# A change to a kernel

A Trainium2 kernel in raw Bass. Each change is traced through the code before it is run; then its result is given, and at the end why.

## The inputs

From the reference program:

~~~python
D_MODEL = 1024
BATCH = 1
SEQ = 1024
DEPTH = 2
GRID_W = 64
CTX_LEN = 256
CONV_WIDTH = 512
CONV_K = 3
N_HEADS = 8
N_KV_HEADS = 2
GROUP = N_HEADS // N_KV_HEADS
HEAD_DIM = 64
ATTN_WIDTH = N_HEADS * HEAD_DIM
KV_WIDTH = N_KV_HEADS * HEAD_DIM
WINDOW = 128
BLOCK = 128
ROPE_THETA = 10000.0
ROPE_FREQS = HEAD_DIM // 4
EPS = 1e-6
NEG = -1e30
IN_COLS = 4 * CONV_WIDTH + 2 * ATTN_WIDTH + 2 * KV_WIDTH + 2 * D_MODEL
kernel_name = "hybrid_conv_swa_dit_block"
_drawn_inputs = setup_inputs
def setup_inputs(seed: int = 0) -> dict:
    key = jax.random.key(seed)
    ks = jax.random.split(key, 14)
    nrm = jax.random.normal
    f32 = jnp.float32
    return {
        "x": nrm(ks[0], (BATCH, SEQ, D_MODEL), f32),
        "c": nrm(ks[1], (BATCH, D_MODEL), f32),
        "ctx": nrm(ks[2], (BATCH, CTX_LEN, D_MODEL), f32),
        "c_ctx": nrm(ks[3], (D_MODEL,), f32),
        "norm_w": 1.0 + 0.02 * nrm(ks[4], (DEPTH, D_MODEL), f32),
        "w_mod": nrm(ks[5], (DEPTH, D_MODEL, 3 * D_MODEL), f32) * (0.5 * D_MODEL ** -0.5),
        "b_mod": 0.01 * nrm(ks[6], (DEPTH, 3 * D_MODEL), f32),
        "w_in": nrm(ks[7], (DEPTH, D_MODEL, IN_COLS), f32) * D_MODEL ** -0.5,
        "conv_w": nrm(ks[8], (DEPTH, CONV_K, CONV_WIDTH), f32) * CONV_K ** -0.5,
        "w_a_out": nrm(ks[9], (DEPTH, CONV_WIDTH, D_MODEL), f32) * CONV_WIDTH ** -0.5,
        "w_b_out": nrm(ks[10], (DEPTH, ATTN_WIDTH, D_MODEL), f32) * ATTN_WIDTH ** -0.5,
        "attn_sink": 0.5 * nrm(ks[11], (DEPTH, N_HEADS), f32),
        "w_o": nrm(ks[12], (DEPTH, D_MODEL, D_MODEL), f32) * D_MODEL ** -0.5,
        "final_norm_w": 1.0 + 0.02 * nrm(ks[13], (D_MODEL,), f32),
    }
def setup_inputs(seed=0):
    import zlib
    import numpy as np
    out = dict(_drawn_inputs(seed))
    spreads = {}
    factors = {'ctx': 5.613, 'norm_w': 7.302, 'b_mod': 6.476, 'attn_sink': 8.0, 'final_norm_w': 2.742}
    for name, (base, spread) in spreads.items():
        noise = np.random.default_rng([zlib.crc32(name.encode()), seed]).standard_normal(out[name].shape)
        drawn = base * np.exp(spread * noise) if base else spread * noise
        out[name] = __import__('jax').numpy.asarray(drawn.astype(out[name].dtype))
    for name, factor in factors.items():
        out[name] = (out[name] * factor).astype(out[name].dtype)
    return out
~~~

## The kernel

This version passes the check below. Parts that the changes do not touch are left out, as marked.

~~~python
import concourse.bass as bass
import numpy as np
from concourse import mybir
from contextlib import ExitStack
F32 = mybir.dt.float32
F32R = mybir.dt.float32r
BF16 = mybir.dt.bfloat16
ACT = mybir.ActivationFunctionType
ALU = mybir.AluOpType
AX = mybir.AxisListType
D, SEQ, CTX, DEPTH, GRID_W = 1024, 1024, 256, 2, 64
CONV, CONV_K, HEADS, KV_HEADS, HD = 512, 3, 8, 2, 64
ATT, BLK, EPS, NEG = HEADS * HD, 128, 1e-6, -1e30
SCALE = HD ** -0.5
P = 128
KT = D // P
CT = CONV // P
PAIRS = HEADS // 2
TOK = SEQ + CTX
C_B, C_C, C_U, C_Z = 0, CONV, 2 * CONV, 3 * CONV
C_Q = 4 * CONV
C_K = C_Q + ATT
C_V = C_K + KV_HEADS * HD
C_ZB = C_V + KV_HEADS * HD
C_GA = C_ZB + ATT
C_GB = C_GA + D
IN_COLS = C_GB + D
CH = 512
X_PARTS = 4
MODS = 3 * KT
MG = 2 * P
SHIFT_SCALE = 2 * D // MG
class Stream:
    def __init__(self, name, tokens, key0):
        self.name, self.T, self.key0 = name, tokens, key0
        self.chunks = [(o, min(CH, tokens - o)) for o in range(0, tokens, CH)]
        self.nch = len(self.chunks)
        self.blocks = tokens // BLK
        self.lat = name == "lat"
    def key_tiles(self, b):
        own = [k for k in (b - 1, b, b + 1) if 0 <= k < self.blocks] if self.lat else []
        return own + [SEQ // BLK + k for k in range(CTX // BLK)]
    def rounds(self, b):
        t = self.key_tiles(b)
        return [t[n:n + 2] for n in range(0, len(t), 2)]
    def round_of(self, b):
        return sum(len(self.rounds(n)) for n in range(b))
LAT = Stream("lat", SEQ, 0)
CTXS = Stream("ctx", CTX, SEQ)
SIDE_TILES = 3
LEAD, FIRST = 4, 10
# ... lines 52 to 55 left out
    at = first
# ... lines 57 to 64 left out
def early(st, b):
    return b >= 2 and len(st.rounds(b - 2)) > 2
def late(st, b):
    return b >= 1 and len(st.rounds(b - 1)) <= 2
def slots_done(parts):
    return [(t, c) for part in parts for t, c, k in part if k == KT - 1]
BODY = {"kv": [1, 1], "attn": [1] * 4, "mixb": [2, 2], "conv": [1] * 4, "mixa": [1, 1, 2] * 2,
        "wout": [1, 1]}
START = {"att_done": 1, "mod_part": 1, "exp_done": 1, "m_done": 1, "pt_copied": 1, "pt_done": 2, "qk_done": 1,
         "tap_done": 1, "slot_read": 1, "av_done": 1, "gb_out": 16}
class Phase:
    def __init__(self, kind, st, layer, base, tile0, slot0, round0, av0):
        self.kind, self.st, self.layer, self.base = kind, st, layer, base
        self.tile0, self.slot0, self.round0, self.av0 = tile0, slot0, round0, av0
def mod_groups(ph):
    if ph.kind != "conv" or ph.layer > 0:
        return 0, 0, 0
    first, layer = (0, 1) if ph.st is LAT else (SHIFT_SCALE, 0)
    return (MODS * P // MG - first) // CT, first, layer
def lows(r):
    return r - r // 3, r // 3
def make_phases():
    order = [("load", CTXS, 0), ("stat", CTXS, 0), ("mod", None, 0)]
    for layer in range(DEPTH):
        last = layer == DEPTH - 1
        for st in (CTXS, LAT):
            order.append(("norm", st, layer))
            if last and st is CTXS:
                order.append(("stat", LAT, layer))
            order.append(("kv", st, layer))
            if last and st is CTXS:
                continue
            order += [(k, st, layer) for k in ("attn", "mixb", "conv", "mixa", "msplit")]
            if not last and st is CTXS:
                order += [("load", LAT, layer), ("stat", LAT, layer)]
            elif not last:
                order += [("mod", None, layer + 1), ("stat", CTXS, layer + 1)]
            order.append(("wout", st, layer))
    order.append(("final", LAT, DEPTH))
    count, out = {k: v for k, v in START.items() if k not in ("slot_read", "av_done", "gb_out")}, []
    tile = slot = rnd = av = 0
    for kind, st, layer in order:
        out.append(Phase(kind, st, layer, dict(count), tile, slot, rnd, av))
        n = st.nch if st else 0
        tiles = slots = rounds = avs = 0
        gain = {}
        if kind == "mod":
            gain = {"mod_done": 1}
            if layer == 0:
                gain.update({"row_ready": SHIFT_SCALE, "row_copied": SHIFT_SCALE,
                             "row_turned": SHIFT_SCALE, "modv_ready": 1})
        elif kind == "load":
            gain = {"xt_mm": 2 * st.blocks, "xt_copied": 2 * st.blocks}
        elif kind == "stat":
            gain = {"sum_done": n, "rms_ready": n, "rstd_ready": n}
        elif kind in ("norm", "final"):
            gain = {}
            if kind == "final":
                gain = {"sum_done": n, "rms_ready": n, "rstd_ready": n}
            else:
                gain.update({"hn_ready": KT * n, "hf_ready": KT * n, "hh_ready": KT * n, "hl_pool": lows(KT * n)[0],
                             "hl_dve": lows(KT * n)[1]})
                if st.lat:
                    gain["x_spilled"] = 16
        elif kind == "kv":
            tiles, slots, rounds = 2, 2 * n, n
# ... lines 131 to 166 left out
        if kind in ("kv", "attn") and st.lat:
# ... lines 168 to 176 left out
def hybrid_block(nc, x, c, ctx, c_ctx, norm_w, w_mod, b_mod, w_in, conv_w, w_a_out, w_b_out,
                 attn_sink, w_o, final_norm_w, cos_t, sin_t, out):
    phases, n_tiles, counters = make_phases()
    stack = ExitStack()
    with stack:
        def sb(name, shape, dt=F32):
            return stack.enter_context(nc.sbuf_tensor(name, shape, dt))
        def zone(*sets):
            made = {}
            for n, tensors in enumerate(sets):
                with ExitStack() as z:
                    for name, shape, dt in tensors:
                        if n == len(sets) - 1:
                            made[name] = sb(name, shape, dt)
                        else:
                            made[name] = z.enter_context(nc.sbuf_tensor(name, shape, dt))
            return made
# ... lines 194 to 197 left out
        ones = sb("ones", [P, P])
# ... lines 199 to 201 left out
        V_NW = 2 * KT
        V_BM = V_NW + DEPTH * KT
        V_CW = V_BM + DEPTH * MODS
        V_FN = V_CW + DEPTH * CONV_K * CT
        V_ALL = V_FN + KT
# ... lines 207 to 264 left out
        acc = {"lat": z4["acc_lat"], "ctx": acc_ctx}
# ... lines 266 to 269 left out
        x_keep = nc.dram_tensor("x_keep", (P, KT, SEQ), F32).ap()
        gb_keep = nc.dram_tensor("gb_keep", (KT, P, SEQ), F32).ap()
        pp = stack.enter_context(nc.psum_tensor("pp", [P, 2, CH], F32))
        pS = stack.enter_context(nc.psum_tensor("pS", [P, 3 * CH], F32))
        pT = stack.enter_context(nc.psum_tensor("pT", [P, 2, CH], F32))
        pO = stack.enter_context(nc.psum_tensor("pO", [P, CH], F32))
        def new_sem(name):
            return stack.enter_context(nc.semaphore(name))
        sem = {n: new_sem(n) for n in counters}
# ... lines 279 to 290 left out
        def count(i, per, first):
            if type(i) is int:
                return max(i * per + first, 0)
            assert first > 0
            return i * per + first
        def at(name, ph, more=0, i=0, per=0):
            return count(i, per, ph.base.get(name, 0) + more)
        def slots_at(ph, s, i=0, per=0):
            return count(i, per, ph.slot0 + s + 1)
        def bank(ph, s):
            return (ph.slot0 + s) % 2
        def reads_at(ph, s, i=0, per=0):
            return count(i, per // 2, (ph.slot0 + s) // 2 + 1 + START["slot_read"])
        def before(ph, kind, of):
            return sum(of(p) for p in phases[:phases.index(ph)] if p.kind == kind)
        def after(ph, kind, st):
            return next(p for p in phases[phases.index(ph):] if (p.kind, p.st) == (kind, st))
        def gb_used(ph):
            return before(ph, "attn", lambda p: PAIRS * p.st.nch)
        def av_turn(ph):
            r = ph.st.round_of(ph.st.blocks)
            assert r % 2 == 0 and ph.av0 % 2 == 0 and ph.slot0 % 2 == 0 and ph.tile0 % 2 == 0
            return r
        def x_made(ph):
            made = next(p for p in phases if (p.kind, p.st, p.layer) == ("wout", LAT, ph.layer - 1))
            return (made.slot0 + KT * made.st.nch) // 2 + START["slot_read"]
        def s_of(ph):
            return 0 if ph.st.lat else 1
        def by_pair(eng, turn):
            with eng.Fori(0, KV_HEADS) as g:
                with eng.Fori(0, PAIRS // KV_HEADS) as j:
                    turn(g * (PAIRS // KV_HEADS) + j, g)
        @block.sync
        def _(sp):
            def load_tile(ph, j, src, i=0, per=0):
                n = ph.tile0 + j
                sp.wait_ge(sem["w_lo"], count(i, per, n - 1))
                dst = raw[:, n % 2, :].rearrange("p (k n) -> p k n", k=src.shape[1])
                sp.dma_start(dst, src).then_inc(raw_in[n % 2], 16)
            place_reg = sp.alloc_register("place")
            def place(value, size):
                sp.reg_mov(place_reg, value * (4 * size))
                return value
            def cols(w, layer, col, n=P):
                if type(col) is not int:
                    place(col, 1)
                return w[layer][:, :, bass.ds(col, n)]
# ... lines 338 to 342 left out
                sp.dma_start(vec_rows[rows:rows + r.shape[0], :], r).then_inc(vec_in, 16)
                rows += r.shape[0]
            assert rows == V_ALL
            sp.dma_start(sink[:], attn_sink.rearrange("(a l) h -> a (l h)", a=1)
                         .to_broadcast([P, DEPTH * HEADS])).then_inc(tab_in, 16)
            sp.dma_start(cos_s[:], cos_t).then_inc(tab_in, 16)
            sp.dma_start(sin_s[:], sin_t).then_inc(tab_in, 16)
            for ph in phases:
                L, st = ph.layer, ph.st
                if ph.kind == "mod":
                    for g in range(SHIFT_SCALE if L == 0 else 0):
                        sp.wait_ge(sem["row_ready"], at("row_ready", ph, g - 3))
                        sp.dma_start(wm[:, g % 4], w_mod_v[L][:, :, g * MG:(g + 1) * MG])\
                            .then_inc(wm_in[g % 4], 16)
                elif ph.kind == "load":
                    src = (x[0] if st.lat else ctx[0]).rearrange("(b p) n -> b p n", p=P)
                    if st.lat:
                        for j in range(2):
                            load_tile(after(ph, "wout", CTXS), j, cols(w_o_v, L, j * P))
                    sp.wait_ge(vec_mm, 1)
                    sp.wait_ge(sem["y_lo"], at("y_lo", ph))
                    sp.wait_ge(sem["row_ready"], at("row_ready", ph))
                    for b in range(st.blocks):
                        if b == 1:
# ... lines 367 to 398 left out
                elif ph.kind == "conv":
                    G, g0, ML = mod_groups(ph)
                    with sp.Fori(0, CT) as i:
                        for j, col in enumerate((C_C, C_U, C_Z, C_B)):
# ... lines 403 to 406 left out
                            src = cols(w_mod_v, ML, i * (G * MG) + (g0 + q) * MG, MG)
                            sp.wait_ge(sem["row_ready"], at("row_ready", ph, q, i, G))
                            if q == 0:
                                for s in (-2, -1):
# ... lines 411 to 463 left out
            def low_part(n, i=0, per=0):
                pool.wait_ge(sem["w_hi"], count(i, per, n + 1))
                pool.wait_ge(sem["w_lo"], count(i, per, n))
                pool.tensor_tensor(wL[:, n % 2, :], raw[:, n % 2, :], wH[:, n % 2, :].bitcast(F32),
                                   ALU.subtract).then_inc(sem["w_lo"], 1)
            def rope_sin(ph, n, i=0, per=0):
                off, w = ph.st.chunks[n]
                pool.wait_ge(sem["rope_shuf"], at("rope_shuf", ph, n + 1, i, per))
                pool.tensor_tensor(rsh[:, 0:w], rsh[:, 0:w], sin_s[:, off:off + w], ALU.mult)\
                    .then_inc(sem["rope_sin"], 1)
# ... lines 474 to 495 left out
                    def pool_pair(i, g, ph=ph, st=st, n=n):
                        rope_sin(ph, 0, i, n)
                        low_part(ph.tile0 + 2, i, 4)
                        for c_ in range(1, n):
                            rope_sin(ph, c_, i, n)
                        for b, parts in enumerate(fills(st)):
                            for t, c_ in slots_done(parts):
                                if c_ == n - 1:
                                    low_part(ph.tile0 + 3 + t, i, 4)
# ... lines 505 to 514 left out
        def _(act):
            def high_part(ph, j, i=0):
                n, body = ph.tile0 + j + 2, BODY[ph.kind]
                if j >= 0:
                    act.wait_ge(sem["mm_done"],
                                slots_at(ph, sum(body[:j + 1]) * ph.st.nch - 1, i, sum(body) * ph.st.nch))
                act.wait_ge(raw_in[n % 2], count(i, len(body) // 2 * 16, 16 * (n // 2 + 1)))
                act.activation(wH[:, n % 2, :], raw[:, n % 2, :], ACT.Copy)\
                    .then_inc(sem["w_hi"], 1)
            def square(ph, r, k, c_, i=0, per=0):
                st = ph.st
                off, w = st.chunks[c_]
                act.wait_ge(sem["sq_added"], at("sq_added", ph, r - 1, i, per))
                act.activation(sq[:, r % 2, 0:w], x_st[st.name][:, k, off:off + w], ACT.Square)\
                    .then_inc(sem["sq_ready"], 1)
            act.preload_act_table(ACT.Exp)
            act.wait_ge(vec_ready, 1)
            act.activation(silu_t[:], vec[:, 0:2 * KT], ACT.Tanh, scale=0.5).then_inc(silu_tanh, 1)
            first_kv = next(p for p in phases if p.kind == "kv")
            for ph in phases:
                L, st, n = ph.layer, ph.st, ph.st.nch if ph.st else 0
                if ph.kind == "mod":
                    for g in range(SHIFT_SCALE if L == 0 else 0):
                        act.wait_ge(sem["row_ready"], at("row_ready", ph, g + 1))
                        act.wait_ge(sem["row_turned"], at("row_turned", ph, g - 1))
                        act.activation(mrow0[:, g % 2], pS[0:2, (g % 2) * CH:(g % 2) * CH + MG],
                                       ACT.Copy).then_inc(sem["row_copied"], 1)
                    if L == 0:
                        high_part(first_kv, -2)
                        high_part(first_kv, -1)
                elif ph.kind == "load":
                    for b in range(st.blocks):
                        act.wait_ge(sem["xt_copied"], at("xt_copied", ph, 2 * (b + 1)))
                        act.wait_ge(sem["sq_added"], at("sq_added", ph, b))
                        act.activation(sq_block, x_st[st.name][:, :, b * P:(b + 1) * P],
                                       ACT.Square).then_inc(sem["sq_ready"], 1)
                elif ph.kind == "stat":
                    act.preload_act_table(ACT.Sqrt)
                    for c_, (off, w) in enumerate(st.chunks):
                        act.wait_ge(sem["sum_done"], at("sum_done", ph, c_ + 1))
                        act.activation(acc[st.name][:, off:off + w], pS[:, c_ * CH:c_ * CH + w],
                                       ACT.Sqrt, bias=eps[:, 0:1], scale=1.0 / D)\
                            .then_inc(sem["rms_ready"], 1)
                    act.preload_act_table(ACT.Exp)
                elif ph.kind == "norm":
                    act.wait_ge(sem["mm_done"], slots_at(ph, -1))
                    for r, (c_, k) in enumerate((c_, k) for c_ in range(n) for k in range(KT)):
                        off, w = st.chunks[c_]
                        act.wait_ge(sem["hn_ready"], at("hn_ready", ph, r + 1))
                        h = hn[:, r % 4, 0:w]
# ... lines 565 to 570 left out
                elif ph.kind == "final":
                    act.preload_act_table(ACT.Sqrt)
                    for c_ in range(n):
                        rows = slice(c_ * CH // P, (c_ + 1) * CH // P)
                        act.wait_ge(sem["sum_done"], at("sum_done", ph, c_ + 1))
                        act.activation(rstd[:, rows], pS[:, c_ * CH:c_ * CH + CH // P], ACT.Sqrt,
                                       bias=eps[:, 0:1], scale=1.0 / D)\
                            .then_inc(sem["rms_ready"], 1)
                    for b in range(SEQ // P):
                        act.wait_ge(sem["rstd_ready"], at("rstd_ready", ph, b * P // CH + 1))
                        act.wait_ge(sem["pt_done"], at("pt_done", ph, 2 * b + 1))
                        act.wait_ge(out_sent[b % 4], 16 * (b // 4))
# ... lines 583 to 585 left out
                    def v_high(c_, ph=ph, st=st):
                        off, w = st.chunks[c_]
                        act.wait_ge(sem["pt_done"], at("pt_done", ph, c_ + 1))
                        t0, nt = (st.key0 + off) // BLK, w // BLK
                        act.activation(v_all[:, t0:t0 + nt, :, 0:HD],
                                       pT[:, (ph.round0 + c_) % 2, 0:w]
                                       .rearrange("p (t g d) -> p t g d", t=nt, g=KV_HEADS),
                                       ACT.Copy).then_inc(sem["pt_hi"], 1)
# ... lines 594 to 623 left out
                elif ph.kind == "attn":
                    nb, R, steps = st.blocks, av_turn(ph), fills(st)
                    act.wait_ge(sem["x_spilled"], at("x_spilled", ph))
                    def act_pair(i, g, ph=ph, st=st, n=n, nb=nb, R=R, steps=steps):
                        def take_q(c_):
                            off, w = st.chunks[c_]
                            act.wait_ge(sem["mm_done"], slots_at(ph, c_, i, 4 * n))
                            free = "rope_out" if st.lat else "stack_lo"
                            act.wait_ge(sem[free], at(free, ph, c_, i, n))
                            act.activation(rraw[:, 0:w], pp[:, bank(ph, c_), 0:w], ACT.Copy)\
                                .then_inc(slot_read[bank(ph, c_)], 1)
                        def stack_q(c_):
                            off, w = st.chunks[c_]
                            if st.lat:
                                act.wait_ge(sem["rope_out"], at("rope_out", ph, c_ + 1, i, n))
                            else:
                                act.wait_ge(slot_read[bank(ph, c_)], reads_at(ph, c_, i, 4 * n))
                            act.wait_ge(sem["qk_done"], at("qk_done", ph, 0, i, nb))
                            r = rout if st.lat else rraw
                            act.activation(q_st[0:HD, 0, off:off + w], r[0:HD, 0:w], ACT.Copy)
                            act.activation(q_st[HD:P, 1, off:off + w], r[HD:P, 0:w], ACT.Copy)\
                                .then_inc(sem["stack_hi"], 1)
                        def pt_high(b, r):
                            rr = st.round_of(b) + r
                            w = len(st.rounds(b)[r]) * 2 * BLK
                            act.wait_ge(sem["pt_done"], at("pt_done", ph, rr + 1, i, R))
                            act.wait_ge(av_done[rr % 2],
                                        count(i, R // 2, START["av_done"] + ph.av0 // 2 + rr // 2))
                            act.activation(ptH[:, rr % 2, 0:w], pT[:, (ph.round0 + rr) % 2, 0:w],
                                           ACT.Copy).then_inc(sem["pt_hi"], 1)
# ... lines 654 to 675 left out
                        def take_out(o):
                            rr = st.round_of(o + 1) - 1
                            act.wait_ge(av_done[rr % 2], count(
                                i, R // 2, START["av_done"] + ph.av0 // 2 + rr // 2 + 1))
                            act.wait_ge(sem["att_done"], at("att_done", ph, o, i, nb))
                            act.activation(o_half[:], pO[HD:P, 0:2 * BLK], ACT.Copy)\
                                .then_inc(sem["att_half"], 1)
# ... lines 683 to 687 left out
                        for b, parts in enumerate(steps):
# ... lines 689 to 693 left out
                            if b < nb:
# ... lines 695 to 699 left out
                                W = len(st.key_tiles(b)) * BLK
# ... lines 701 to 725 left out
                elif ph.kind == "conv":
                    G = mod_groups(ph)[0]
                    def copy_row(q, i, ph=ph, st=st, G=G):
                        if q < G:
                            act.wait_ge(sem["row_ready"], at("row_ready", ph, q + 1, i, G))
                            act.wait_ge(sem["row_turned"], at("row_turned", ph, 0, i, 1))
                            act.activation(mrow[st.name][:, q], pS[0:2, q * CH:q * CH + MG],
                                           ACT.Copy).then_inc(sem["row_copied"], 1)
                    act.wait_ge(sem["mm_done"], slots_at(ph, -1))
                    act.wait_ge(sem["y_lo"], at("y_lo", ph))
# ... lines 736 to 783 left out
                    def wout_turn(i, more=True, ph=ph, n=n):
                        for j in range(2):
                            for c_ in range(n):
                                act.wait_ge(slot_read[bank(ph, j * n + c_)],
                                            reads_at(ph, j * n + c_, i, 2 * n))
                                square(ph, j * n + c_, i * 2 + j, c_, i, 2 * n)
                            if more:
                                high_part(ph, j, i)
# ... lines 792 to 799 left out
        def _(dve):
            def rope(ph, n, s, i=0, turn=0, slots=0):
                off, w = ph.st.chunks[n]
                dve.wait_ge(sem["stack_lo"], at("stack_lo", ph, n, i, turn))
                dve.wait_ge(slot_read[bank(ph, s)], reads_at(ph, s, i, slots))
                dve.tensor_tensor(rout[:, 0:w], rraw[:, 0:w], cos_s[:, off:off + w], ALU.mult)\
                    .then_inc(sem["rope_cos"], 1)
                dve.stream_shuffle(rsh[:, 0:w], rraw[:, 0:w], list(range(16, 32)) + list(range(16)))\
                    .then_inc(sem["rope_shuf"], 1)
                dve.wait_ge(sem["rope_cos"], at("rope_cos", ph, n + 1, i, turn))
                dve.wait_ge(sem["rope_sin"], at("rope_sin", ph, n + 1, i, turn))
                dve.tensor_tensor(rout[:, 0:w], rout[:, 0:w], rsh[:, 0:w], ALU.add)\
                    .then_inc(sem["rope_out"], 1)
            def low_part(ph, j, i=0, per=0):
                if ph.st is CTXS:
                    n = ph.tile0 + j + 2
                    dve.wait_ge(sem["w_hi"], count(i, per, n + 1))
                    dve.wait_ge(sem["w_lo"], count(i, per, n))
                    dve.tensor_tensor(wL[:, n % 2, :], raw[:, n % 2, :],
                                      wH[:, n % 2, :].bitcast(F32), ALU.subtract)\
                        .then_inc(sem["w_lo"], 1)
            def add_square(ph, r, c_, i=0, per=0):
                off, w = ph.st.chunks[c_]
                a = acc[ph.st.name][:, off:off + w]
                dve.wait_ge(sem["sq_ready"], at("sq_ready", ph, r + 1, i, per))
                dve.wait_ge(sem["sq_added"], at("sq_added", ph, r, i, per))
                dve.tensor_tensor(a, a, sq[:, r % 2, 0:w], ALU.add).then_inc(sem["sq_added"], 1)
            dve.wait_ge(vec_mm, 1)
            dve.tensor_copy(vec[:], pO[:, 0:V_ALL]).then_inc(vec_ready, 1)
            dve.wait_ge(tab_in, 48)
            dve.tensor_scalar(nsink[:], sink[:], -1.0, None, ALU.mult).then_inc(nsink_ready, 1)
            dve.wait_ge(vec_ready, 1)
            dve.wait_ge(silu_tanh, 1)
            dve.scalar_tensor_tensor(
                out=silu_c[:].rearrange("p (k s) -> p s k", s=2),
                in0=silu_t[:].rearrange("p (s k) -> p s k", s=2), scalar=1.0,
                in1=vec[:, 0:2 * KT].rearrange("p (s k) -> p s k", s=2),
                op0=ALU.add, op1=ALU.mult).then_inc(silu_ready, 1)
            dve.wait_ge(nsink_ready, 1)
            for ph in phases:
                L, st, n = ph.layer, ph.st, ph.st.nch if ph.st else 0
                s_ = s_of(ph) if st else 0
                if ph.kind == "mod":
                    if L == 0:
                        dve.wait_ge(sem["row_turned"], at("row_turned", ph, SHIFT_SCALE))
                        for s in range(2):
                            last = dve.scalar_tensor_tensor(
                                out=modv[:, L, 0:2 * KT, s],
                                in0=pO[:, 0:4 * KT].rearrange("p (t s) -> p t s", s=2)[:, :, s],
                                scalar=0.5, in1=vec[:, V_BM:V_BM + 2 * KT],
                                op0=ALU.mult, op1=ALU.add)
                        last.then_inc(sem["modv_ready"], 1)
                        dve.wait_ge(sem["modv_ready"], at("modv_ready", ph, 1))
                    dve.wait_ge(sem["mod_part"], at("mod_part", ph))
                    for s in range(2):
# ... lines 855 to 864 left out
                    def sum_squares(b, ph=ph, st=st):
                        dve.wait_ge(sem["sq_ready"], at("sq_ready", ph, b + 1))
                        dve.tensor_reduce(acc[st.name][:, b * P:(b + 1) * P],
                                          sq_block.rearrange("p k t -> p t k"), AX.X, ALU.add)\
                            .then_inc(sem["sq_added"], 1)
# ... lines 870 to 879 left out
                elif ph.kind == "stat":
                    rms = acc[st.name]
                    for c_, (off, w) in enumerate(st.chunks):
                        dve.wait_ge(sem["rms_ready"], at("rms_ready", ph, c_ + 1))
                        dve.reciprocal(rms[:, off:off + w], rms[:, off:off + w])\
                            .then_inc(sem["rstd_ready"], 1)
                elif ph.kind == "norm":
                    src, rms = x_st[st.name], acc[st.name]
                    def h_low(r, ph=ph):
                        off, w = ph.st.chunks[r // KT]
                        h = hH[:, r % KT, off:off + w].bitcast(F32)
                        dve.wait_ge(sem["hh_ready"], at("hh_ready", ph, r + 1))
                        dve.tensor_tensor(hL[:, r % KT, off:off + w], hn[:, r % 4, 0:w], h,
                                          ALU.subtract).then_inc(sem["hl_dve"], 1)
# ... lines 894 to 906 left out
                elif ph.kind == "final":
                    for c_ in range(n):
                        rows = slice(c_ * CH // P, (c_ + 1) * CH // P)
                        dve.wait_ge(sem["rms_ready"], at("rms_ready", ph, c_ + 1))
                        dve.reciprocal(rstd[:, rows], rstd[:, rows]).then_inc(sem["rstd_ready"], 1)
                    for b in range(SEQ // P):
                        dve.wait_ge(sem["rstd_ready"], at("rstd_ready", ph, b * P // CH + 1))
                        dve.wait_ge(sem["pt_done"], at("pt_done", ph, 2 * b + 2))
                        dve.wait_ge(out_sent[b % 4], 16 * (b // 4))
                        dve.tensor_scalar(o_rows[:, b % 4, CH:D], pT[:, (ph.round0 + 1) % 2, :],
                                          rstd[:, b:b + 1], None, ALU.mult).then_inc(out_right, 1)
                elif ph.kind == "kv":
                    low_part(ph, 0)
# ... lines 920 to 941 left out
                elif ph.kind == "attn":
                    nb, R, steps = st.blocks, av_turn(ph), fills(st)
                    def dve_pair(i, g, ph=ph, L=L, st=st, n=n, nb=nb, R=R, steps=steps):
# ... lines 945 to 948 left out
                        dve.tensor_scalar(v_cur[:, mine], v_all[:, mine, g, :].bitcast(F32), 1.0,
                                          None, ALU.mult).then_inc(sem["vcur_ready"], 1)
                        def q_chunk(c_):
                            off, w = st.chunks[c_]
                            if st.lat:
                                rope(ph, c_, c_, i, n, 4 * n)
                                dve.wait_ge(sem["rope_out"], at("rope_out", ph, c_ + 1, i, n))
                            r = rout if st.lat else rraw
                            dve.wait_ge(sem["stack_hi"], at("stack_hi", ph, c_ + 1, i, n))
                            dve.tensor_tensor(q_st[HD:P, 0, off:off + w], r[0:HD, 0:w],
                                              q_st[0:HD, 0, off:off + w].bitcast(F32), ALU.subtract)
                            dve.tensor_tensor(q_st[0:HD, 1, off:off + w], r[HD:P, 0:w],
                                              q_st[HD:P, 1, off:off + w].bitcast(F32), ALU.subtract)\
                                .then_inc(sem["stack_lo"], 1)
                        def pt_low(b, r):
                            rr = st.round_of(b) + r
                            w = len(st.rounds(b)[r]) * 2 * BLK
                            dve.wait_ge(sem["pt_hi"], at("pt_hi", ph, rr + 1, i, R))
                            dve.tensor_tensor(ptL[:, rr % 2, 0:w], pT[:, (ph.round0 + rr) % 2, 0:w],
                                              ptH[:, rr % 2, 0:w].bitcast(F32), ALU.subtract)\
                                .then_inc(sem["pt_copied"], 1)
                        def side_slot(t, c_):
                            if t == 0:
                                gate_z(c_)
                            if c_ == n - 1:
                                low_part(ph, 1 + t, i, 4)
                        def gate_z(c_):
                            off, w = st.chunks[c_]
                            dve.wait_ge(sem["gate_tanh"], at("gate_tanh", ph, c_ + 1, i, n))
                            dve.scalar_tensor_tensor(out=szb[:, off:off + w],
                                                     in0=gst[:, c_ % 2, 0:w],
                                                     scalar=1.0, in1=pp[:, bank(ph, n + c_), 0:w],
                                                     op0=ALU.add, op1=ALU.mult)\
                                .then_inc(slot_read[bank(ph, n + c_)], 1)
                        def add_halves(o):
                            q = slice(o * BLK, (o + 1) * BLK)
                            y = yb[st.name]
                            dve.wait_ge(sem["att_half"], at("att_half", ph, o + 1, i, nb))
                            dve.tensor_tensor(y[0:HD, i, q], pO[0:HD, 0:BLK], o_half[:, 0:BLK],
                                              ALU.add)
                            dve.tensor_tensor(y[HD:P, i, q], pO[0:HD, BLK:2 * BLK],
                                              o_half[:, BLK:2 * BLK], ALU.add)\
                                .then_inc(sem["att_done"], 1)
                        q_chunk(0)
                        low_part(ph, 0, i, 4)
                        for b, parts in enumerate(steps):
                            rounds = len(st.rounds(b - 1)) if b else 0
                            par = b % 2
                            if b < nb:
                                W = len(st.key_tiles(b)) * BLK
# ... lines 999 to 1071 left out
                elif ph.kind == "conv":
# ... lines 1073 to 1079 left out
                    with dve.Fori(0, CT) as i:
# ... lines 1081 to 1130 left out
                        if G:
                            dve.wait_ge(sem["row_turned"], at("row_turned", ph, 1, i, 1))
                            for s in range(2):
                                last = dve.scalar_tensor_tensor(
# ... lines 1135 to 1171 left out
                elif ph.kind == "wout":
                    dve.memset(acc[st.name][:, 0:st.T], 0.0).then_inc(sem["acc_zero"], 1)
                    dve.wait_ge(sem["acc_zero"], at("acc_zero", ph, 1))
                    dve.wait_ge(sem["mod_part"], at("mod_part", ph))
                    gates = modv[:, L].rearrange("p t s -> p (t s)")
                    with dve.Fori(0, KT // 2) as i:
                        for j in range(2):
                            for c_, (off, w) in enumerate(st.chunks):
# ... lines 1180 to 1190 left out
                                if L == DEPTH - 1:
                                    dve.tensor_scalar(xe, xe, vec[:, bass.ds(i * 2 + (V_FN + j), 1)],
                                                      None, ALU.mult).then_inc(sem["out_scaled"], 1)
                            low_part(ph, j, i, 2)
        @block.tensor
        def _(pe):
            def k_step(ph, j, s, c_, k, kts, a_hi, a_lo, e=0):
                off, w = ph.st.chunks[c_]
                wb = (ph.tile0 + j) % 2
                col = (k * (KT // kts) + e) * P
                o = pp[:, bank(ph, s), 0:w]
                hi, lo = wH[:, wb, col:col + P], wL[:, wb, col:col + P]
                ah, al = a_hi[:, k, off:off + w], a_lo[:, k, off:off + w]
                pe.matmul(o, hi, ah, start=(k == 0), stop=False)
                pe.matmul(o, hi, al, start=False, stop=False)
                return pe.matmul(o, lo, ah, start=False, stop=(k == kts - 1))
            def open_slot(ph, s, i=0, per=0):
                pe.wait_ge(slot_read[bank(ph, s - 2)], reads_at(ph, s - 2, i, per))
            def open_tile(ph, j, i=0, per=0):
                pe.wait_ge(sem["w_lo"], count(i, per, ph.tile0 + j + 1))
            def project(ph, j, s0, a_hi, a_lo, kts=KT, outs=1, i=0, tiles=0, slots=0, ready=None,
                        first=0):
                open_tile(ph, j, i, tiles)
# ... lines 1214 to 1224 left out
            def score_pieces(st, b, h):
                tiles = st.key_tiles(b)
                pieces, masks = [], []
                for t, kb in enumerate(tiles):
                    col = (h * len(tiles) + t) * BLK
                    if pieces and col % CH and pieces[-1][1] + pieces[-1][2] == kb * BLK:
                        pieces[-1][2] += BLK
                    else:
                        pieces.append([col, kb * BLK, BLK])
                    if st.lat and kb < st.blocks and kb != b:
                        masks.append((col, mask_prev if kb < b else mask_next))
                return pieces, masks
            pe.wait_ge(const_ready, 10)
            pe.wait_ge(vec_in, 16 * 6)
            pe.transpose(pO[:, 0:V_ALL], vec_rows[:], ident[0:V_ALL, 0:V_ALL]).then_inc(vec_mm, 1)
            pe.wait_ge(silu_ready, 1)
            for ph in phases:
                L, st, n = ph.layer, ph.st, ph.st.nch if ph.st else 0
                if ph.kind == "mod":
                    def turn_row(g, ph=ph):
                        pe.wait_ge(sem["row_copied"], at("row_copied", ph, g + 1))
                        for h in range(2):
                            last = pe.matmul(pO[:, 4 * g + 2 * h:4 * g + 2 * h + 2],
                                             mrow0[:, g % 2, h * P:(h + 1) * P],
                                             ident[0:2, 0:2], start=True, stop=True)
                        last.then_inc(sem["row_turned"], 1)
                    pe.wait_ge(sem["rms_ready"], at("rms_ready", ph))
                    for g in range(SHIFT_SCALE if L == 0 else 0):
                        pe.wait_ge(wm_in[g % 4], 16 * (g // 4 + 1))
                        pe.wait_ge(sem["row_copied"], at("row_copied", ph, g - 1))
                        for k in range(KT):
                            last = pe.matmul(pS[0:2, (g % 2) * CH:(g % 2) * CH + MG],
                                             silu_c[:, 2 * k:2 * k + 2], wm[:, g % 4, k, :],
                                             start=(k == 0), stop=(k == KT - 1))
                        last.then_inc(sem["row_ready"], 1)
                        if g:
                            turn_row(g - 1)
                    if L == 0:
                        turn_row(SHIFT_SCALE - 1)
                elif ph.kind == "load":
                    earlier = before(ph, "load", lambda p: p.st.blocks // 2)
                    pe.wait_ge(sem["pt_copied"], at("pt_copied", ph))
                    for b in range(st.blocks):
                        pe.wait_ge(xr_in[b % 2], 16 * (earlier + b // 2 + 1))
                        for h in range(2):
                            pe.wait_ge(sem["xt_copied"], at("xt_copied", ph, 2 * b + h - 1))
                            for k in range(4):
# ... lines 1272 to 1275 left out
                elif ph.kind in ("stat", "final"):
                    pe.wait_ge(sem["exp_done"], at("exp_done", ph))
                    pe.wait_ge(sem["row_copied"], at("row_copied", ph))
                    pe.wait_ge(sem["mod_part"], at("mod_part", ph))
                    pe.wait_ge(sem["rms_ready"], at("rms_ready", ph))
                    made = next(p for p in reversed(phases[:phases.index(ph)])
                                if p.kind in ("load", "wout") and p.st is st)
                    pe.wait_ge(sem["sq_added"], at("sq_added", made, st.blocks if made.kind == "load"
                                                   else KT * n))
                    if ph.kind == "stat":
                        for c_, (off, w) in enumerate(st.chunks):
                            pe.matmul(pS[:, c_ * CH:c_ * CH + w], ones[:],
                                      acc[st.name][:, off:off + w],
                                      start=True, stop=True).then_inc(sem["sum_done"], 1)
                    else:
                        for c_ in range(n):
                            for t in range(CH // P):
                                tok = c_ * CH + t * P
                                last = pe.matmul(pS[:, c_ * CH + t:c_ * CH + t + 1],
                                                 acc[st.name][:, tok:tok + P], ones[:, 0:1],
                                                 start=True, stop=True)
                            last.then_inc(sem["sum_done"], 1)
# ... lines 1298 to 1328 left out
                elif ph.kind == "attn":
                    nb, R, steps = st.blocks, av_turn(ph), fills(st)
                    def pe_pair(i, g, ph=ph, st=st, n=n, nb=nb, R=R, steps=steps):
                        project(ph, 0, 0, hH, hL, i=i, tiles=4, slots=4 * n)
                        def side(part):
                            for t, c_, k in part:
                                s = (t + 1) * n + c_
                                if c_ == 0 and k == 0:
                                    open_tile(ph, t + 1, i, 4)
                                if k == 0:
                                    open_slot(ph, s, i, 4 * n)
                                last = k_step(ph, t + 1, s, c_, k, KT, hH, hL)
                                if k == KT - 1:
                                    last.then_inc(sem["mm_done"], 1)
                        def scores(b):
                            pe.wait_ge(sem["stack_lo"], at("stack_lo", ph, b * BLK // CH + 1, i, n))
                            pe.wait_ge(sem["exp_done"], at("exp_done", ph, 2 * b, i, 2 * nb))
                            for h in range(2):
# ... lines 1347 to 1358 left out
                        def turn_round(b, r):
                            rr = st.round_of(b) + r
                            pe.wait_ge(sem["pt_copied"], at("pt_copied", ph, rr - 1, i, R))
                            for t in range(len(st.rounds(b)[r])):
                                for h in range(2):
                                    key = (2 * r + t) * BLK
                                    last = pe.transpose(
                                        pT[:, (ph.round0 + rr) % 2,
                                           (2 * t + h) * BLK:(2 * t + h + 1) * BLK],
                                        prob[:, b % 2, h, key:key + BLK], ident[:])
                            last.then_inc(sem["pt_done"], 1)
# ... lines 1370 to 1410 left out
                elif ph.kind == "conv":
                    G = mod_groups(ph)[0]
# ... lines 1413 to 1415 left out
                    with pe.Fori(0, CT) as i:
                        for j in range(4):
                            project(ph, j, j * n, hH, hL, i=i, tiles=4, slots=4 * n)
                            if j < G:
                                pe.wait_ge(sem["wmt_in"], at("wmt_in", ph, 16 * (j + 1), i, 16 * G))
                                pe.wait_ge(sem["row_copied"],
                                           at("row_copied", ph, j + 1 - G, i, G))
                                for k in range(KT):
                                    last = pe.matmul(pS[0:2, j * CH:j * CH + MG],
                                                     silu_c[:, 2 * k:2 * k + 2], wmt[:, k, :],
                                                     start=(k == 0), stop=(k == KT - 1))
                                last.then_inc(sem["row_ready"], 1)
                        if G:
                            pe.wait_ge(sem["row_copied"], at("row_copied", ph, G, i, G))
                            pe.wait_ge(sem["mod_part"], at("mod_part", ph, 0, i, 1))
                            for t in range(2 * G):
                                last = pe.matmul(
                                    pO[:, 2 * t:2 * t + 2],
                                    mrow[st.name][:, t // 2, t % 2 * P:(t % 2 + 1) * P],
                                    ident[0:2, 0:2], start=True, stop=True)
                            last.then_inc(sem["row_turned"], 1)
                elif ph.kind == "mixa":
                    pe.wait_ge(sem["y_lo"], at("y_lo", ph))
# ... lines 1439 to 1450 left out
def rope_tables():
    freqs = HD // 4
    p, t = np.arange(P)[:, None], np.arange(SEQ)[None, :]
    inv_freq = (10000.0 ** (-np.arange(freqs, dtype=np.float32) / freqs)).astype(np.float32)
    place = np.where((p // 32) % 2 == 0, t // GRID_W, t % GRID_W).astype(np.float32)
    ang = place * inv_freq[p % freqs]
    sign = np.where((p // freqs) % 2 == 0, -1.0, 1.0).astype(np.float32)
    return np.cos(ang).astype(np.float32), (np.sin(ang) * sign).astype(np.float32)
_INS = ["x", "c", "ctx", "c_ctx", "norm_w", "w_mod", "b_mod", "w_in", "conv_w", "w_a_out",
        "w_b_out", "attn_sink", "w_o", "final_norm_w"]
def kernel(**inputs):
# ... lines 1462 to 1467 left out
    args = [nc.dram_tensor(n, a.shape, mybir.dt.from_np(a.dtype), kind="ExternalInput").ap()
            for n, a in arrays.items()]
    out = nc.dram_tensor("out", (1, SEQ, D), F32, kind="ExternalOutput").ap()
# ... lines 1471 to 1474 left out
~~~

## The check

Each version is built for the chip and then run in the instruction-level simulator with its race detector on. The run must end, and the outputs must be finite and agree with the reference within bounds. A version can fail by a data race, a semaphore race, a deadlock, NaN or inf, wrong values, a read of memory that it has not written, or a refusal by the build. The simulator fills memory that was never written with NaN and refuses most reads of bytes that still belong to an earlier tile.

## Change 1, to the kernel above

~~~diff
--- before.py
+++ after.py
@@ -30,6 +30,7 @@
 MODS = 3 * KT
 MG = 2 * P
 SHIFT_SCALE = 2 * D // MG
+ROWS = {"rows_a": range(SHIFT_SCALE - 2), "rows_b": range(SHIFT_SCALE - 2, SHIFT_SCALE)}
 class Stream:
     def __init__(self, name, tokens, key0):
         self.name, self.T, self.key0 = name, tokens, key0
@@ -84,7 +85,8 @@
 def lows(r):
     return r - r // 3, r // 3
 def make_phases():
-    order = [("load", CTXS, 0), ("stat", CTXS, 0), ("mod", None, 0)]
+    order = [("load", CTXS, 0), ("rows_a", None, 0), ("stat", CTXS, 0), ("rows_b", None, 0),
+             ("mod", None, 0)]
     for layer in range(DEPTH):
         last = layer == DEPTH - 1
         for st in (CTXS, LAT):
@@ -111,8 +113,9 @@
         if kind == "mod":
             gain = {"mod_done": 1}
             if layer == 0:
-                gain.update({"row_ready": SHIFT_SCALE, "row_copied": SHIFT_SCALE,
-                             "row_turned": SHIFT_SCALE, "modv_ready": 1})
+                gain["modv_ready"] = 1
+        elif kind in ROWS:
+            gain = dict.fromkeys(("row_ready", "row_copied", "row_turned"), len(ROWS[kind]))
         elif kind == "load":
             gain = {"xt_mm": 2 * st.blocks, "xt_copied": 2 * st.blocks}
         elif kind == "stat":
@@ -314,6 +317,10 @@
         def x_made(ph):
             made = next(p for p in phases if (p.kind, p.st, p.layer) == ("wout", LAT, ph.layer - 1))
             return (made.slot0 + KT * made.st.nch) // 2 + START["slot_read"]
+        rows_a = next(p for p in phases if p.kind == "rows_a")
+        def sums(st, c_):
+            bank_ = c_ if st.lat else 2
+            return pS[:, bank_ * CH:(bank_ + 1) * CH]
         def s_of(ph):
             return 0 if ph.st.lat else 1
         def by_pair(eng, turn):
@@ -349,9 +356,9 @@
             sp.dma_start(sin_s[:], sin_t).then_inc(tab_in, 16)
             for ph in phases:
                 L, st = ph.layer, ph.st
-                if ph.kind == "mod":
-                    for g in range(SHIFT_SCALE if L == 0 else 0):
-                        sp.wait_ge(sem["row_ready"], at("row_ready", ph, g - 3))
+                if ph.kind in ROWS:
+                    for g in ROWS[ph.kind]:
+                        sp.wait_ge(sem["row_ready"], at("row_ready", rows_a, g - 3))
                         sp.dma_start(wm[:, g % 4], w_mod_v[L][:, :, g * MG:(g + 1) * MG])\
                             .then_inc(wm_in[g % 4], 16)
                 elif ph.kind == "load":
@@ -533,13 +540,13 @@
             first_kv = next(p for p in phases if p.kind == "kv")
             for ph in phases:
                 L, st, n = ph.layer, ph.st, ph.st.nch if ph.st else 0
-                if ph.kind == "mod":
-                    for g in range(SHIFT_SCALE if L == 0 else 0):
-                        act.wait_ge(sem["row_ready"], at("row_ready", ph, g + 1))
-                        act.wait_ge(sem["row_turned"], at("row_turned", ph, g - 1))
+                if ph.kind in ROWS:
+                    for g in ROWS[ph.kind]:
+                        act.wait_ge(sem["row_ready"], at("row_ready", rows_a, g + 1))
+                        act.wait_ge(sem["row_turned"], at("row_turned", rows_a, g - 1))
                         act.activation(mrow0[:, g % 2], pS[0:2, (g % 2) * CH:(g % 2) * CH + MG],
                                        ACT.Copy).then_inc(sem["row_copied"], 1)
-                    if L == 0:
+                    if ph.kind == "rows_b":
                         high_part(first_kv, -2)
                         high_part(first_kv, -1)
                 elif ph.kind == "load":
@@ -552,7 +559,7 @@
                     act.preload_act_table(ACT.Sqrt)
                     for c_, (off, w) in enumerate(st.chunks):
                         act.wait_ge(sem["sum_done"], at("sum_done", ph, c_ + 1))
-                        act.activation(acc[st.name][:, off:off + w], pS[:, c_ * CH:c_ * CH + w],
+                        act.activation(acc[st.name][:, off:off + w], sums(st, c_)[:, 0:w],
                                        ACT.Sqrt, bias=eps[:, 0:1], scale=1.0 / D)\
                             .then_inc(sem["rms_ready"], 1)
                     act.preload_act_table(ACT.Exp)
@@ -841,7 +848,7 @@
                 s_ = s_of(ph) if st else 0
                 if ph.kind == "mod":
                     if L == 0:
-                        dve.wait_ge(sem["row_turned"], at("row_turned", ph, SHIFT_SCALE))
+                        dve.wait_ge(sem["row_turned"], at("row_turned", ph))
                         for s in range(2):
                             last = dve.scalar_tensor_tensor(
                                 out=modv[:, L, 0:2 * KT, s],
@@ -1240,18 +1247,17 @@
             pe.wait_ge(silu_ready, 1)
             for ph in phases:
                 L, st, n = ph.layer, ph.st, ph.st.nch if ph.st else 0
-                if ph.kind == "mod":
-                    def turn_row(g, ph=ph):
-                        pe.wait_ge(sem["row_copied"], at("row_copied", ph, g + 1))
+                if ph.kind in ROWS:
+                    def turn_row(g):
+                        pe.wait_ge(sem["row_copied"], at("row_copied", rows_a, g + 1))
                         for h in range(2):
                             last = pe.matmul(pO[:, 4 * g + 2 * h:4 * g + 2 * h + 2],
                                              mrow0[:, g % 2, h * P:(h + 1) * P],
                                              ident[0:2, 0:2], start=True, stop=True)
                         last.then_inc(sem["row_turned"], 1)
-                    pe.wait_ge(sem["rms_ready"], at("rms_ready", ph))
-                    for g in range(SHIFT_SCALE if L == 0 else 0):
+                    for g in ROWS[ph.kind]:
                         pe.wait_ge(wm_in[g % 4], 16 * (g // 4 + 1))
-                        pe.wait_ge(sem["row_copied"], at("row_copied", ph, g - 1))
+                        pe.wait_ge(sem["row_copied"], at("row_copied", rows_a, g - 1))
                         for k in range(KT):
                             last = pe.matmul(pS[0:2, (g % 2) * CH:(g % 2) * CH + MG],
                                              silu_c[:, 2 * k:2 * k + 2], wm[:, g % 4, k, :],
@@ -1259,7 +1265,7 @@
                         last.then_inc(sem["row_ready"], 1)
                         if g:
                             turn_row(g - 1)
-                    if L == 0:
+                    if ph.kind == "rows_b":
                         turn_row(SHIFT_SCALE - 1)
                 elif ph.kind == "load":
                     earlier = before(ph, "load", lambda p: p.st.blocks // 2)
@@ -1284,7 +1290,7 @@
                                                    else KT * n))
                     if ph.kind == "stat":
                         for c_, (off, w) in enumerate(st.chunks):
-                            pe.matmul(pS[:, c_ * CH:c_ * CH + w], ones[:],
+                            pe.matmul(sums(st, c_)[:, 0:w], ones[:],
                                       acc[st.name][:, off:off + w],
                                       start=True, stop=True).then_inc(sem["sum_done"], 1)
                     else:
~~~

### Trace

1. Hunks in order.
 - `ROWS`: `SHIFT_SCALE = 2*1024/256 = 8`, so rows_a is g = 0..5 and rows_b is g = 6, 7.
 - `make_phases` order: load ctx, rows_a, stat ctx, rows_b, mod. Gains of `row_ready`, `row_copied` and `row_turned` are 6 and 2. `mod` keeps `mod_done` and `modv_ready`.
 - `rows_a`, `sums`: the stat output goes to pS bank 2 for ctx and to bank c_ for lat.
 - SP: wm loads by row phase, counted from `rows_a`.
 - ACT: row copies pS to `mrow0`, `high_part` after rows_b, and the Sqrt input.
 - DVE: `row_turned` wait in mod.
 - PE: row matmuls, turns into pO, loss of the `rms_ready` wait, and the stat output.

2. Counts. START has none of the three row semaphores, so `ph.base.get(name, 0)` gives base 0 at rows_a, 6 at stat ctx and rows_b, and 8 at mod. The totals equal the old 8, so later conv waits keep their numbers. The old DVE wait was 0 + 8; `at("row_turned", ph)` at mod is also 8. For the new phases `n = st.nch if st else 0` tolerates `st` None, as `mod` already needed. The middle of `make_phases` is partly left out. Its visible test `if kind in ("kv", "attn") and st.lat` stops before `st` for the new kinds.

3. wm on SP. g = 0..3 wait `row_ready` at `max(g-3,0)` = 0; g = 4 waits 1, g = 5 waits 2, g = 6 waits 3, g = 7 waits 4. Slot `g % 4` was last read by row g-4, whose last matmul makes `row_ready` g-3. PE waits `wm_in[g % 4] >= 16 * (g // 4 + 1)`: 16 for g = 0..3 and 32 for g = 4..7. Could a second DMA on one `wm_in` confuse the first wait? The second is issued only after `row_ready` shows that PE passed the first wait. The DMA page of the Trainium skill says that only the full 16 shows all data landed, and each wait asks for a full multiple. The DMAs come after the ctx load on SP, as before.

4. PE and ACT in rows_a, by hand.
 - g = 0: `row_copied >= 0` after the max, matmuls to bank 0, `row_ready` 1.
 - ACT copies row 0 (`row_ready >= 1`, `row_turned >= 0`), giving `row_copied` 1.
 - g = 1: bank 1, `row_ready` 2; turn_row(0) waits `row_copied >= 1`, giving `row_turned` 1.
 - g = 2: `row_copied >= 1` protects bank 0 from overwrite before row 0 was copied. ACT copies row 2 into `mrow0[:, 0]` after `row_turned >= 1`.
 - g = 5: `row_copied >= 4`, `row_ready` 6, then turn_row(4) waits `row_copied >= 5`, giving `row_turned` 5.

 Row 5 is not turned inside rows_a. ACT can still copy it: it asks `row_ready >= 6` and `row_turned >= 4`, both met.

5. Does the stat phase between the halves deadlock? PE waits `row_copied >= 6`, which step 4 supplies without turn 5. The `sq_added` wait names the ctx load, fed by ACT squares that precede ACT's row copies and by DVE sums. PE has already done the transposes that feed them. `exp_done`, `mod_part` and `rms_ready` are at their starting values. PE then writes bank 2 and raises `sum_done`; ACT, past its copies, does the Sqrt and raises `rms_ready`; DVE does the reciprocal. No engine waits on rows_b here.

6. rows_b. g = 6: `row_copied >= 5`, bank 0, `row_ready` 7; turn_row(5) waits 6 and gives `row_turned` 6. ACT's copy 6 needs `row_turned >= 5` and overwrites row 4's half of `mrow0`, already turned. g = 7: `row_copied >= 6`, bank 1, `row_ready` 8; turn_row(6) waits 7. ACT's copy 7 needs `row_turned >= 6`, met before. turn_row(7) waits 8 and gives `row_turned` 8. `if g:` is true at 6, so the row left over from rows_a is turned exactly once. DVE in mod then sees 8 and reads pO[:, 0:32], all eight groups of four columns.

7. Removed wait `pe.wait_ge(sem["rms_ready"], at("rms_ready", ph))`. It kept row 0 off bank 0 while ACT read the ctx sums there. Now the ctx sums use pS columns 1024..1535, and `pS` has `3 * CH` columns, so bank 2 exists. While ACT reads bank 2, PE writes banks 0 and 1 for rows 6 and 7. The PSUM page of the Trainium skill says that two engines on different banks run clean. In layer 1 the mod phase on PE had only that wait, and the following stat asks `rms_ready` itself.

8. Other users of bank 2. Layer 0 lat scores come after the ctx projections from h, which need the rstd made from these sums; that chain orders ACT's read before PE's write. Layer 1: the lat conv has `G = 12 // 4 = 3`, so row j = 2 uses bank 2; the ctx stat waits `row_copied` at its base, after all those copies. Lat scores in all three banks are covered by `exp_done`. The stat for lat in layer 1 waits the ctx `rms_ready`. `scores` is partly left out, but its printed wait and the data chain suffice here.

9. pO. Turns now start before the ctx statistics. The earlier reader is DVE's `vec` copy of `pO[:, 0:V_ALL]`; PE waits `silu_ready`, raised after DVE waited `vec_ready`. The load transposes go through the `xt_` chain, and their target lines are left out; PE's own queue keeps its writes in issue order, and a pO reader there would be on unseen lines. Row results stay in pO through the stat, which writes only pS.

10. New early write: `mrow0` by ACT now comes after the load squares rather than after the Sqrt. Its allocation lies in left-out lines. Could it share bytes with `sq_block`, still being summed by DVE? Nothing printed puts it there, and no guess is made. `wm` raises less doubt: SP had no stat wait before its loads, so its DMA could already land this early.

11. Operands. `sums(st, c_)[:, 0:w]` is a slice of a slice: ctx has one chunk, w = 256, one bank. PE writes and ACT reads the same view. Copy between the Exp and Sqrt preloads needs no switch, since the ScalarE page of the Trainium skill says that copy is in every set. `high_part(first_kv, ...)` still follows the last row copy.

12. Weighing. No fault is met in the printed lines. The riskiest new access is row matmuls in banks 0 and 1 beside ACT's ctx Sqrt. It is closed by `bank_ = c_ if st.lat else 2`, with `row_copied` guarding each bank's reuse. The residual doubt is the unseen allocation of `mrow0`, which could give a race. The forecast is a pass.

Verdict before the run: it passes the check (chance of passing: 83 in 100).

### Result

The version passed the check.

## Why change 1 passed

A near version deadlocked:

~~~text
DeadlockException: Deadlock detected!
simulate(): machine quiescent with 31 timeline(s) still parked — deadlock:
  core 0 I-126: parked on SemWait { wait: SyncWait { sync_type: semaphore, id: 146, ant_name: Some("w_lo"), wait_mode: sem_ge_reg, wait_value: None, wait_reg: Some("SP_tmp_123") }, receive_overhead_ns: 0 }
  core 0 I-1416: parked on SemWait { wait: SyncWait { sync_type: semaphore, id: 111, ant_name: Some("hn_ready"), wait_mode: sem_ge_imm, wait_value: Some(1), wait_reg: None }, receive_overhead_ns: 8 }
[cut]
~~~

From that version to this one:

~~~diff
--- before.py
+++ after.py
@@ -849,5 +849,5 @@
                 if ph.kind == "mod":
                     if L == 0:
-                        dve.wait_ge(sem["row_turned"], at("row_turned", ph, SHIFT_SCALE))
+                        dve.wait_ge(sem["row_turned"], at("row_turned", ph))
                         for s in range(2):
                             last = dve.scalar_tensor_tensor(
~~~

The weakest place is DVE's first wait in the layer 0 `mod` phase. `at` adds its third argument, `more`, to the semaphore's count in `ph.base`. Before the change the row counts were `mod`'s own gain, so the base was 0 and `SHIFT_SCALE` = 8 gave a target of 8. Now rows_a gains 6 and rows_b gains 2 before `mod`, so the base is already 8, and `at("row_turned", ph)` asks for exactly the eight turns.

The near version kept `SHIFT_SCALE` there and asked for 16. PE makes only 8 turns up to that point; later ones come from conv, behind this `mod`. DVE therefore stops before it writes `modv`. The message prints a wait for `hn_ready` at 1, which matches ACT's norm wait, and an SP wait on `w_lo`; both are likely downstream of DVE. The entry for `row_turned` itself is not among the lines printed. The rule, from the code, is that a phase's base already contains every gain of earlier phases.

The moved statistics hold too. `bank_ = c_ if st.lat else 2` keeps the ctx sums out of banks 0 and 1, where rows 6 and 7 are written, and the row waits count from `rows_a`, so both halves share one sequence.

The trace in hindsight. The forecast was right. Step 2 decided it: it compared the old target "0 + 8" with the new base of 8 at mod, and step 6 supplied the eighth turn. One statement is false, without effect on the verdict: step 8 puts the lat conv with `G` = 3 under layer 1, but `mod_groups` returns 0 for `ph.layer > 0`, so it is layer 0's lat conv, which runs before layer 1's ctx stat. The recount agrees: 6 + 2 rows, turn 5 carried across the split, `G` = 12 // 4 = 3 for layer 0's lat conv. Steps 2, 8, 9 and 10 touched left-out lines, and said so for the phase table, `scores`, the load's transposes and `mrow0`'s allocation. The pass settles in the simulator the doubts about pO and about `mrow0` sharing bytes; behaviour on the chip is not run.

To carry over. When work moves out of a phase into an earlier one and waits are written as phase base plus an offset, recompute each target left in the old phase, since the base now already includes the moved increments.
